# Two-layer adaptive-norm decoder trunk with gated dense and sparse attention

A Trainium2 kernel in raw Bass, and a series of changes to it. Each change is traced through the code, then its result is given.

The kernel runs two decoder layers over 256 tokens, each with a mixer of gated attention heads and a gated FFN. The sync engine streams weight units into `raw`; the scalar engine makes `w_hi`, the vector engine subtracts to make `w_lo`, and the tensor engine sums three products for each pair. Modulation tables are built from pieces of `w_ada`, which `add_pieces` accumulates on the vector engine and the Pool engine reduces across partitions. Layer 0's first scale and shift come instead from eight blocks of `ada_first`, which pass through the three slots of `first_at`. Every engine runs its own program, and counted semaphores order exchanges between engines as well as many dependent steps on one engine.

## The inputs

The reference program's inputs, by name, type and shape:

~~~text
x: float32 [1, 256, 1024]
c: float32 [1, 1024]
positions: int32 [1, 256]
w_ada: float32 [2, 1024, 6144]
b_ada: float32 [2, 6144]
g_pre_mix: float32 [2, 1024]
g_post_mix: float32 [2, 1024]
w_in: float32 [2, 1024, 7240]
w_out: float32 [2, 1024, 1024]
g_pre_ffn: float32 [2, 1024]
g_post_ffn: float32 [2, 1024]
w_gate: float32 [2, 1024, 2816]
w_up: float32 [2, 1024, 2816]
w_down: float32 [2, 2816, 1024]
~~~

## The kernel

This version passes the check below. Parts that the changes do not touch are left out, as marked.

~~~python
from contextlib import ExitStack
import numpy as np
import concourse.bass as bass
from concourse import mybir
P = 128
D = 1024
SEQ = 256
DEPTH = 2
TT = SEQ // P
KT = D // P
DH = 128
HALF = DH // 4 // 2
IH, IDH = 8, 64
IHALF = IDH // 4 // 2
FF = 2816
N_TOP = SEQ // 4
THETA = 500000.0
EPS = 1e-6
NEG = -1e30
TAKEN = -3e38
SCALE = DH ** -0.5
KV_HEADS = 2
UNIT = 2048
SMALL = IDH + IH
HALF_QI = IH * IDH // 2
FIRST_COLS = (SMALL + HALF_QI, HALF_QI)
N_CHUNK = 15
FIRST_HEAD = 3
HEAD_CHUNKS = ([(False, h) for h in range(4)] + [(True, 0), (False, 4), (True, 2), (False, 5)]
               + [(True, 4), (False, 6), (True, 6), (False, 7)])
N_FF = FF // 256
OUT_UNIT = 1 + 2 * (N_CHUNK - 1)
FFN_UNIT = OUT_UNIT + KT // 2
UNITS = FFN_UNIT + 3 * N_FF
RAW, RING = 3, 5
PIECE = 1024
PARTS = 6
ADA_RING = 2
FIRST_RING = 3
FIRST_ORDER = ((0, False), (0, True), (1, False), (1, True), (2, False), (3, False), (2, True), (4, False),
               (5, False), (6, False), (3, True), (7, False), (4, True))
N_CONST = P + 3 * P + HALF
# ... lines 43 to 45 left out
ALU = mybir.AluOpType
ACT = mybir.ActivationFunctionType
SH1, SC1, GT1, SH2, SC2, GT2 = range(6)
def up_unit(j):
    return FFN_UNIT + (3 * j - 1 if j else 0)
def down_unit(j):
    return FFN_UNIT + (3 * j + 4 if j < N_FF - 1 else 3 * j + 2)
def chunk_units(l, c):
    if c > 1:
        return [2 * c - 1, 2 * c]
    return ([0, 2], [1])[c] if l == 0 else ([0, 1], [2])[c]
def unit_cols(l, u):
    return KT // 2 * FIRST_COLS[0] if u in chunk_units(l, 0) else UNIT
def two_pi_parts():
    rest, parts = 2 * np.pi, []
    for low in (9, 21, 33, 45):
        part = np.floor(rest * 2.0 ** low) / 2.0 ** low
        parts.append(float(part))
        rest -= part
    return parts
RSQRT_BITS = float(0x5F3759DF - 2 ** 22 - 2 ** 31)
NEWTON = 3
ROUND = 1.5 * 2.0 ** 23
PI_IN = 3.1415925
SPLITS = {2: [u + RING for u in (0, 1, 2)], 3: [u + RING for u in (3, 4)]} \
    | {s: [u + RING for u in chunk_units(0, s - 1)] for s in range(4, N_CHUNK + 1)} \
    | {N_CHUNK + 1: [OUT_UNIT + RING], N_CHUNK + 2: [OUT_UNIT + 1 + RING]}
MADE = [p for l in range(DEPTH) for p in (
    (l, GT1), (l, SC2), (l, SH2), (l, GT2), (l + 1, SC1), (l + 1, SH1))][:PARTS * DEPTH - 2]
MIX_PIECES = {1: (2, 0)} | {s: (1, 1) for s in (2, 3, 4)} | {s: (1, 0) for s in (5, 6, 7)} \
    | {s: (1, 1) for s in range(8, 14)} | {14: (1, 0)}
FIRST_PIECES = MIX_PIECES | {1: (0, 0), 9: (2, 1), 13: (2, 1)}
MIX_TABLES = ((8, 12), (5, 11))
def mix_pieces(l, s):
    return (MIX_PIECES if l else FIRST_PIECES).get(s, (0, 0))
TOP_STEPS = range(5, 5 + N_TOP // 16)
def ffn_pieces(l):
    if l + 1 < DEPTH:
        return (2, 3, 3, 2, 3, 2, 3, 2, 2, 2, 0), (4, 8)
    return (1, 1, 1, 1, 1, 1, 1, 1, 0, 0, 0), (9,)
def up_splits(j):
    ahead = [OUT_UNIT + 2 + RING, OUT_UNIT + 3 + RING] if j == 0 else [down_unit(j - 2) + RING] if j > 1 else []
    return ahead, [up_unit(j) + RING, up_unit(j) + 1 + RING]
FIRST_SPLIT = (0, 1, 3, 6)
FIRST_FILL = (30, 4, 4)
MIXER_FILL, FFN_FILL, TURN_FILL = 16, 23, 4
TURN_AT = 7
NORMS = [(-1, False, "x", t) for t in range(TT)] + [n for l in range(DEPTH) for n in (
    (l, mid, of, t) for mid in (True, False) for t in range(TT) for of in ("yx" if mid or l + 1 < DEPTH else "y"))]
OWN_NORMS = [n for n, (l, _, of, t) in enumerate(NORMS) if of == "x"]
POOL_NORMS = [n for n in range(len(NORMS)) if n not in OWN_NORMS]
def last_norm(n):
    return max((m for m in range(n) if NORMS[m][3] == NORMS[n][3]), default=None)
ATTENDED = [(dsa, h + b) for dsa, h in HEAD_CHUNKS for b in range(1 + dsa)]
HEADS = len(ATTENDED)
def hybrid_decoder_trunk(nc, x_in, c_in, pos_in, const_in, c_row, cols_in, ada_first, w_ada, b_ada, gains, w_stream, out):
    with ExitStack() as ctx:
        def sb(name, shape, dt=F32):
            return ctx.enter_context(nc.sbuf_tensor(name, shape, dt))
        def sem(name):
            return ctx.enter_context(nc.semaphore(name))
        ps = ctx.enter_context(nc.psum_tensor("ps", [P, 8, 512], F32))
        QKT, SCO, PTB, OUT = 4, 5, 6, 7
# ... lines 109 to 144 left out
        ident = const[:, 0:P]
        causal = const[:, P:4 * P]
        inv_freq = const[:, 4 * P:4 * P + HALF]
        ones = sb("ones", [P, P])
        pos = sb("pos", [P, TT], I32)
        cT = sb("cT", [P, KT])
        cs = sb("cs", [P, KT])
        cols = sb("cols", [P, 3, KT])
        first_scale = sb("first_scale", [P, KT])
        first_shift = sb("first_shift", [P, 2, KT])
        posf = sb("posf", [P, TT])
        ang = sb("ang", [P, 7, TT, HALF])
        cos_t = sb("cos_t", [P, TT, 2 * HALF])
        sin_t = sb("sin_t", [P, TT, 2 * HALF])
        icos_t = sb("icos_t", [P, TT, 2 * IHALF])
        isin_t = sb("isin_t", [P, TT, 2 * IHALF])
        wis = sb("wis", [P, TT, IH])
        gtmp = kiT[:, :].rearrange("p (t n) -> p t n", t=TT)
        max8 = sb("max8", [P, 2, 8])
# ... lines 164 to 220 left out
        s_av = sem("head_out")
        s_turn = sem("act_turned")
        s_y = sem("sublayer_out")
        s_up = sem("up_projected")
        s_c_row = sem("c_row_landed")
        s_c_rows = sem("silu_c_rows")
        s_mod = sem("first_scale_summed_and_x_turned")
        s_xn = sem("x_normed")
        s_first_sh = sem("first_shift_summed")
        s_first_cols = sem("first_scale_and_shift_ready")
        s_first_h = sem("first_h_made")
        s_first_hi = sem("first_hi_split")
        s_first_lo = sem("first_lo_split")
        N_MM, N_ROPE, N_QT, N_TURN, N_SPLIT = 2 * N_CHUNK, N_CHUNK, N_CHUNK - 2, 12 + 2 * N_FF, 12 + 2 * N_FF
        first_at = (mixed[:, :, :].rearrange("p t n -> p (t n)"),
                    wide_t[:, 0:2, :].rearrange("p t n -> p (t n)"), wide_t[:, 2:4, :].rearrange("p t n -> p (t n)"))
        def piece_at(n):
            return ada[:, n % ADA_RING, :], s_ada[n % ADA_RING], 16 * (n // ADA_RING + 1)
        def mm_no(c, t):
            return 2 * t + c + 1 if c < 2 else 2 * c + t + 1
        def turn_no(kind, i):
            return {"h1": -4, "mix": 0, "h2": 4, "m": 8}[kind] + i + 1
        def is_head(c):
            return FIRST_HEAD <= c < N_CHUNK
        def is_pair(c):
            return is_head(c) and HEAD_CHUNKS[c - FIRST_HEAD][0]
        def vhead(c, b=0):
            dsa, h = HEAD_CHUNKS[c - FIRST_HEAD]
            return ATTENDED.index((dsa, h + b))
        def last_head(c):
            return vhead(c, 1 if is_pair(c) else 0)
# ... lines 252 to 254 left out
        N_USED = len(used_units[0])
# ... lines 256 to 265 left out
        def wait_rstd(eng, n):
            if n in OWN_NORMS:
                eng.wait_ge(s_own_rstd, OWN_NORMS.index(n) + 1)
            else:
                eng.wait_ge(s_rstd, POOL_NORMS.index(n) + 1)
        def wait_multiplied(eng, U):
            l, u = U // UNITS, U % UNITS
            if u in used_units[l]:
                eng.wait_ge(s_used, l * N_USED + used_units[l].index(u) + 1)
            elif u < OUT_UNIT:
                c = [chunk_units(l, c)[-1] for c in range(N_CHUNK)].index(u)
# ... lines 277 to 281 left out
            else:
                j = [up_unit(j) + 1 for j in range(N_FF)].index(u)
                eng.wait_ge(s_up, 2 * (l * N_FF + j) + 2)
        block = ctx.enter_context(nc.Block())
        @block.sync
        def _(sp):
            pieces = [0]
            def load_unit(l, u):
                U = l * UNITS + u
                if U >= DEPTH * UNITS:
                    return
                if U >= RAW:
                    sp.wait_ge(s_lo, U - RAW + 1)
                n = unit_cols(U // UNITS, U % UNITS)
                sp.dma_start(raw[:, U % RAW, 0:n], w_stream[U // UNITS, U % UNITS, :, 0:n]).then_inc(s_raw[U % RAW], 16)
            def load_pieces(count):
                for _ in range(count):
                    n = pieces[0]
                    l, part = MADE[n // KT]
                    dst, landed, _ = piece_at(n)
                    if n >= ADA_RING:
                        sp.wait_ge(s_adause, n - ADA_RING + 1)
                    k = n % KT
                    sp.dma_start(dst, w_ada[l, k * P:(k + 1) * P, part * D:(part + 1) * D]).then_inc(landed, 16)
                    pieces[0] += 1
            sp.dma_start(cT[:], c_in).then_inc(s_c, 16)
            sp.dma_start(x[:, :, :], x_in).then_inc(s_x, 16)
            sp.dma_start(c_rows, c_row.broadcast_to([P, D])).then_inc(s_c_row, 16)
            sp.dma_start(const[:], const_in).then_inc(s_const, 16)
            sp.dma_start(pos[:], pos_in).then_inc(s_const, 16)
            sp.dma_start(cols[:, :, :], cols_in).then_inc(s_cols, 16)
            for i, is_unit in FIRST_ORDER:
                if is_unit:
                    load_unit(0, i)
                    continue
                if i >= FIRST_RING:
                    sp.wait_ge(s_mod, i - FIRST_RING + 1)
                    sp.wait_ge(s_first_sh, i - FIRST_RING + 1)
                sp.dma_start(first_at[i % FIRST_RING], ada_first[i, :, :]).then_inc(s_first[i % FIRST_RING], 16)
            for l in range(DEPTH):
                if l:
                    for u in range(RAW, RING):
                        load_unit(l, u)
                    load_pieces(sum(mix_pieces(l, 1)))
                for s in range(2, N_CHUNK + 3):
                    for half in range(2):
                        for u in SPLITS[s][:-1] if half == 0 else SPLITS[s][-1:]:
                            load_unit(l, u)
                        load_pieces(mix_pieces(l, s)[half])
                for j in range(N_FF):
                    ahead, behind = up_splits(j)
                    many = ffn_pieces(l)[0][j]
                    for u in ahead:
                        load_unit(l, u)
                    load_pieces(max(many - 2, 0))
                    load_unit(l, behind[0])
                    load_pieces(min(many, 1))
                    load_unit(l, behind[1])
                    load_pieces(many > 1)
            for t in range(TT):
                for i in range(2):
# ... lines 343 to 345 left out
            sp.wait_ge(s_out, 2 * 16 * TT)
        @block.gpsimd
        def _(pool):
            links = [0]
            def link(ins):
                ins.then_inc(s_pool, 1)
                links[0] += 1
                pool.wait_ge(s_pool, links[0])
            zeroed = [0]
            def seed(buf, l, part, landed):
                nc.gpsimd.memset(buf[:, :], 0.0).then_inc(s_zero, 1)
                zeroed[0] += 1
                pool.wait_ge(s_zero, zeroed[0])
                pool.dma_start(buf[0:1, :], b_ada[l:l + 1, part * D:(part + 1) * D]).then_inc(landed, 16)
            def reduce(n, i):
                pool.wait_ge(s_adause, KT * (n + 1))
                nc.gpsimd.partition_all_reduce(acc[:, :], tables[i][:, :], P, bass.bass_isa.ReduceOp.add).then_inc(s_reduced, 1)
                pool.wait_ge(s_reduced, n + 1)
            def finish(n, i, l, which):
                reduce(n, i)
                pool.dma_start(tables[i][:, :], gains[which, l:l + 1, :].broadcast_to([P, D])).then_inc(s_gain, 16)
            def finish_shift(n, done):
                reduce(n, 2)
                nc.gpsimd.tensor_copy(shift_t[:, :], acc[:, :]).then_inc(s_shift, 1)
                pool.wait_ge(s_shift, done)
# ... lines 371 to 446 left out
        def _(act):
            def split_hi(l, u):
                U = l * UNITS + u
# ... lines 450 to 504 left out
            def copy_qkT(l, c):
                act.wait_ge(s_qT, l * N_QT + c - 1)
                if c == 2:
                    nc.scalar.activation(kbT[:, :], ps[:, QKT, :], ACT.Copy).then_inc(s_qkT, 1)
                    return
                if c > FIRST_HEAD:
                    act.wait_ge(s_sco, l * HEADS + last_head(c - 1) + 1)
                nc.scalar.activation(qkT[:, :], ps[:, QKT, :], ACT.Copy).then_inc(s_qkT, 1)
            def copy_index(l):
                act.wait_ge(s_iT, l * 3 + 1)
                nc.scalar.activation(kiT[:, :], ps[:, OUT, 0:SEQ], ACT.Copy).then_inc(s_iqk, 1)
                for i, bank in enumerate((QKT, PTB)):
                    act.wait_ge(s_iT, l * 3 + 2 + i)
                    nc.scalar.activation(region[:, 512 * i:512 * i + 512], ps[:, bank, :], ACT.Copy).then_inc(s_iqk, 1)
            def rectify(l, i):
                act.wait_ge(s_logit, 4 * l + i + 1)
# ... lines 521 to 525 left out
            def act_hi(l, kind, i, dst, src):
                act.wait_ge(s_turn, l * N_TURN + turn_no(kind, i))
                nc.scalar.activation(dst, src, ACT.Copy).then_inc(s_act_hi, 1)
            def h_hi(l, kind, t):
                for i in range(2):
                    act_hi(l, kind, 2 * t + i, t_hi[:, 4 * i:4 * i + 4, t * P:(t + 1) * P],
                           ps[:, PTB + i, :].rearrange("p (k n) -> p k n", k=4))
            def mix_hi(l, i):
                act_hi(l, "mix", i, m_hi[:, i % 2, :, :], ps[:, QKT, :].rearrange("p (k n) -> p k n", k=2))
            def m_hi_split(l, j, t):
                if j > 1:
                    wait_multiplied(act, l * UNITS + down_unit(j - 2))
                act_hi(l, "m", 2 * j + t, m_hi[:, j % 2, :, t * P:(t + 1) * P],
                       ps[:, PTB + t, 0:256].rearrange("p (k n) -> p k n", k=2))
# ... lines 540 to 556 left out
            def border(l, mid):
                to, kind = (l, "h2") if mid else (l + 1, "h1")
                own = [n for n, norm in enumerate(NORMS) if norm[:2] == (l, mid)]
                for n in own:
                    if l >= 0 and NORMS[n][2:] == ("x", 1):
                        h_hi(to, kind, 0)
                    sum_squares(n)
                if l >= 0 and to < DEPTH:
                    h_hi(to, kind, 1)
            def first_hi(k):
# ... lines 567 to 569 left out
                nc.scalar.activation(ffn_m[:, k % 2, :], ps[:, QKT + k % 4, 0:SEQ], ACT.Identity,
                                     bias=first_shift[:, 1, k:k + 1], scale=first_scale[:, k:k + 1]).then_inc(s_first_h, 1)
                act.wait_ge(s_first_h, k + 1)
                nc.scalar.activation(t_hi[:, k, :], ffn_m[:, k % 2, :], ACT.Copy).then_inc(s_first_hi, 1)
            act.wait_ge(s_c, 16)
            nc.scalar.activation(cs[:, :], cT[:, :], ACT.Silu).then_inc(s_cs, 1)
            sum_squares(0)
            act.wait_ge(s_c_row, 16)
            nc.scalar.activation(c_rows, c_rows, ACT.Silu).then_inc(s_c_rows, 1)
            for k in range(KT):
                if k in FIRST_SPLIT:
# ... lines 581 to 586 left out
            for l in range(DEPTH):
# ... lines 588 to 624 left out
                for j in range(N_FF):
# ... lines 626 to 630 left out
                    for t in range(TT):
                        if t:
                            for u in ahead[1:]:
                                split_hi(l, u)
                        act.wait_ge(s_up, 2 * (l * N_FF + j) + t + 1)
                        n = l * N_FF + j
                        if n:
                            act.wait_ge(s_m, 2 * n + t - 1)
                        nc.scalar.activation(ffn_s[:, t, :], ps[:, QKT + t, 0:256], ACT.Silu).then_inc(s_silu, 1)
                    m_hi_split(l, j, 0)
                    split_hi(l, behind[0])
# ... lines 642 to 646 left out
        def _(dve):
            links = [0]
            def link(ins):
                ins.then_inc(s_dve, 1)
                links[0] += 1
                dve.wait_ge(s_dve, links[0])
            def split_lo(l, u):
                U = l * UNITS + u
                if U >= DEPTH * UNITS:
                    return
                n = unit_cols(U // UNITS, U % UNITS)
                dve.wait_ge(s_hi, U + 1)
                nc.vector.tensor_tensor(w_lo[:, U % RING, 0:n], raw[:, U % RAW, 0:n],
                                        w_hi[:, U % RING, 0:n].bitcast(F32), ALU.subtract).then_inc(s_lo, 1)
            pieces = [0]
            def add_pieces(many):
                for _ in range(many):
                    m = pieces[0]
                    k, part = m % KT, m // KT
                    buf = tables[part % 3]
                    if k == 0:
                        dve.wait_ge(s_bias[part % 3], 16 * (part // 3 + 1))
                    src, landed, count = piece_at(m)
                    dve.wait_ge(landed, count)
                    if m:
                        dve.wait_ge(s_adause, m)
                    nc.vector.scalar_tensor_tensor(out=buf[:, :], in0=src, scalar=cs[:, k:k + 1],
                                                   in1=buf[:, :], op0=ALU.mult, op1=ALU.add).then_inc(s_adause, 1)
                    pieces[0] += 1
            def first_rms():
                tiles = [(rms[:, t, 0:1], rstd[:, t:t + 1], rms[:, t, 1:2], ssq[:, t:t + 1]) for t in range(TT)]
                done = [0, 0]
                def linked(t, ins):
                    ins.then_inc(s_dve, 1)
                    links[0] += 1
                    done[t] = links[0]
                for t, (u, y, e, sq) in enumerate(tiles):
                    linked(t, nc.vector.tensor_scalar(u, sq, EPS, 0.5, ALU.add, ALU.mult))
                for t, (u, y, e, sq) in enumerate(tiles):
                    dve.wait_ge(s_dve, done[t])
                    linked(t, nc.vector.tensor_scalar(y.bitcast(I32), u.bitcast(I32), -0.5, RSQRT_BITS, ALU.mult, ALU.add))
                for step in range(NEWTON):
                    for t, (u, y, e, sq) in enumerate(tiles):
# ... lines 690 to 694 left out
                        if step < NEWTON - 1:
                            linked(t, ins)
                        else:
                            ins.then_inc(s_own_rstd, 1)
            def first_h(k):
                block = first_at[k % FIRST_RING]
                dve.wait_ge(s_first[k % FIRST_RING], 16 * (k // FIRST_RING + 1))
                if k:
                    dve.wait_ge(s_first_sh, k)
                nc.vector.tensor_tensor_reduce(junk, block[:, D:], c_rows, 1.0, 0.0, ALU.mult, ALU.add,
                                               first_shift[:, 0, k:k + 1]).then_inc(s_first_sh, 1)
                dve.wait_ge(s_mod, k + 1)
                nc.vector.tensor_scalar(first_scale[:, k:k + 1], ps[:, QKT + k % 4, SEQ:SEQ + 1], cols[:, 1, k:k + 1],
                                        cols[:, 0, k:k + 1], ALU.add, ALU.mult)
                dve.wait_ge(s_first_sh, k + 1)
                nc.vector.tensor_tensor(first_shift[:, 1, k:k + 1], first_shift[:, 0, k:k + 1], cols[:, 2, k:k + 1],
                                        ALU.add).then_inc(s_first_cols, 1)
            def first_lo(k):
                dve.wait_ge(s_first_hi, k + 1)
                nc.vector.tensor_tensor(t_lo[:, k, :], ffn_m[:, k % 2, :], t_hi[:, k, :].bitcast(F32),
                                        ALU.subtract).then_inc(s_first_lo, 1)
            def make_table(n):
                table, extra = ((gate_t, 0.0), (scale_t, 1.0))[(n - 1) % 2]
                dve.wait_ge(s_gain, 16 * n)
                nc.vector.scalar_tensor_tensor(out=table[:, :], in0=acc[:, :], scalar=extra, in1=table[:, :],
                                               op0=ALU.add, op1=ALU.mult).then_inc(s_table, 1)
            def rotate(src, dst, heads, width, cos, sin, done):
                half = width // 2
                a = rope_a[:, 0:TT * heads * width].rearrange("p (t h w) -> p t h w", t=TT, h=heads)
                b = rope_b[:, 0:TT * heads * width].rearrange("p (t h w) -> p t h w", t=TT, h=heads)
# ... lines 725 to 763 left out
            def mask_scores(l, v):
                n = l * HEADS + v
                dve.wait_ge(s_sco, n + 1)
                if n:
                    dve.wait_ge(s_exp, n)
                m = keep if ATTENDED[v][0] else causal
                for t, cols in enumerate((slice(0, P), slice(P, 3 * P))):
                    ins = nc.vector.tensor_tensor_reduce(sx[:, cols], ps[:, SCO, cols], m[:, cols], -SCALE, 3e38,
                                                         ALU.add, ALU.min, nmax[:, v % 2, t:t + 1])
                ins.then_inc(s_ttr, 1)
            def gate_head(l, c, b):
                v = vhead(c, b)
                dsa, h = ATTENDED[v]
                merge = any(other == h for _, other in ATTENDED[:v])
                gates = pj[:, c % 3, :, (128 + 256 * b if dsa else 384):][:, :, 0:P]
                dve.wait_ge(s_exp, l * HEADS + v + 1)
                nc.vector.reciprocal(rinv[:, :], rsum[:, v % 2, :])
                link(nc.vector.tensor_scalar(gates, gates, 0.5, 0.5, ALU.mult, ALU.add))
                dve.wait_ge(s_av, l * HEADS + v + 1)
                cols = slice(h * DH, (h + 1) * DH)
                for t in range(TT):
                    dst = gtmp[:, t, :] if merge else mixed[:, t, cols]
                    ins = nc.vector.scalar_tensor_tensor(out=dst, in0=ps[:, OUT, t * P:(t + 1) * P],
                                                         scalar=rinv[:, t:t + 1], in1=gates[:, t, :],
                                                         op0=ALU.mult, op1=ALU.mult)
                if merge:
                    link(ins)
                    ins = nc.vector.tensor_tensor(mixed[:, :, cols], mixed[:, :, cols], gtmp, ALU.add)
                ins.then_inc(s_gated, 1)
                dve.wait_ge(s_gated, l * HEADS + v + 1)
# ... lines 794 to 805 left out
            def take_top(last):
                for t, cols in enumerate((slice(0, P), slice(P, 3 * P))):
                    ins = nc.vector.max(max8[:, t, :], score[:, cols])
                link(ins)
                for t, cols in enumerate((slice(0, P), slice(P, 3 * P))):
                    ins = nc.vector.match_replace(score[:, cols], max8[:, t, :], score[:, cols], TAKEN)
                link(ins)
                if last:
                    link(nc.vector.tensor_scalar(keep[:, :], score[:, :], 0.5 * TAKEN, NEG, ALU.is_gt, ALU.mult))
                    link(nc.vector.tensor_tensor(keep[:, :], keep[:, :], causal, ALU.add))
            def act_lo(l, kind, i, dst, src, hi):
                dve.wait_ge(s_act_hi, l * N_SPLIT + turn_no(kind, i))
                nc.vector.tensor_tensor(dst, src, hi.bitcast(F32), ALU.subtract).then_inc(s_act_lo, 1)
            def h_lo(l, kind, t):
                for i in range(2):
                    at = (slice(None), slice(4 * i, 4 * i + 4), slice(t * P, (t + 1) * P))
                    act_lo(l, kind, 2 * t + i, t_lo[at], ps[:, PTB + i, :].rearrange("p (k n) -> p k n", k=4), t_hi[at])
            def mix_lo(l, i):
                at = (slice(None), i % 2, slice(None), slice(None))
                act_lo(l, "mix", i, m_lo[at], ps[:, QKT, :].rearrange("p (k n) -> p k n", k=2), m_hi[at])
            def m_lo_split(l, j, t):
                at = (slice(None), j % 2, slice(None), slice(t * P, (t + 1) * P))
                act_lo(l, "m", 2 * j + t, m_lo[at], ps[:, PTB + t, 0:256].rearrange("p (k n) -> p k n", k=2), m_hi[at])
            def scaled(t):
                nc.vector.tensor_tensor(hbuf[:, t, :], x[:, t, :], scale_t[:, :], ALU.mult).then_inc(s_dve, 1)
                links[0] += 1
                made[t] = links[0]
            def normed(l, mid, t):
# ... lines 834 to 839 left out
                for i in range(2):
                    cols = slice(512 * i, 512 * i + 512)
                    shift = shift_t[:, cols]
                    nc.vector.scalar_tensor_tensor(out=hbuf[:, t, cols], in0=hbuf[:, t, cols],
                                                   scalar=rstd[:, t:t + 1], in1=shift,
                                                   op0=ALU.mult, op1=ALU.add).then_inc(s_h, 1)
            def gated(l, mid, t):
                dve.wait_ge(s_sq, NORMS.index((l, mid, "y", t)) + 1)
                nc.vector.tensor_tensor(hbuf[:, t, :], ps[:, 2 * t:2 * t + 2, :].rearrange("p b n -> p (b n)"),
                                        gate_t[:, :], ALU.mult).then_inc(s_dve, 1)
                links[0] += 1
                made[t] = links[0]
            def added(l, mid, t):
                wait_rstd(dve, NORMS.index((l, mid, "y", t)))
                dve.wait_ge(s_dve, made[t])
                if not mid and l + 1 == DEPTH:
                    for i in range(2):
                        cols = slice(512 * i, 512 * i + 512)
                        nc.vector.scalar_tensor_tensor(out=x[:, t, cols], in0=hbuf[:, t, cols], scalar=rstd[:, t:t + 1],
                                                       in1=x[:, t, cols], op0=ALU.mult, op1=ALU.add).then_inc(s_final, 1)
                    return
                nc.vector.scalar_tensor_tensor(out=x[:, t, :], in0=hbuf[:, t, :], scalar=rstd[:, t:t + 1],
                                               in1=x[:, t, :], op0=ALU.mult, op1=ALU.add).then_inc(s_xup, 1)
                dve.wait_ge(s_xup, 4 * l + (0 if mid else 2) + t + 1)
            made = [0, 0]
            def border(l, mid):
                to, kind = (l, "h2") if mid else (l + 1, "h1")
                more = to < DEPTH
                gated(l, mid, 0)
                added(l, mid, 0)
                if more:
                    dve.wait_ge(s_table, 4 * l + (2 if mid else 4))
                    scaled(0)
                    dve.wait_ge(s_shift, 2 * l + (1 if mid else 2))
                    normed(l, mid, 0)
                gated(l, mid, 1)
                if more:
                    h_lo(to, kind, 0)
                added(l, mid, 1)
                if more:
                    scaled(1)
                    normed(l, mid, 1)
                    h_lo(to, kind, 1)
            nc.vector.memset(ones[:, :], 1.0).then_inc(s_ones, 1)
            dve.wait_ge(s_ones, 1)
            dve.wait_ge(s_x, 16)
            nc.vector.tensor_tensor_reduce(junk, x[:, 1, :], x[:, 1, :], 1.0 / D, 0.0, ALU.mult, ALU.add,
                                           ssq[:, 1:2]).then_inc(s_sq, 1)
            dve.wait_ge(s_cols, 16)
            link(nc.vector.tensor_scalar(cols[:, 1, :], cols[:, 1, :], 1.0, None, ALU.add))
            dve.wait_ge(s_sq, TT)
            first_rms()
# ... lines 892 to 895 left out
            for k in range(KT):
                first_h(k)
                if k in FIRST_SPLIT:
                    split_lo(0, FIRST_SPLIT.index(k))
                first_lo(k)
            split_lo(0, RING - 1)
            for l in range(DEPTH):
                if l:
                    for u in range(RAW, RING):
                        split_lo(l, u)
                    add_pieces(sum(mix_pieces(l, 1)))
                for s in range(2, N_CHUNK + 1):
                    if is_head(s - 2):
                        mask_scores(l, vhead(s - 2))
                    if s == 2:
                        rope(l, 0)
                    if s - 1 < N_CHUNK:
                        rope(l, s - 1)
                    if s in (3, 4):
                        add_index(l, 2 * (s - 3))
                    if is_head(s - 3):
                        gate_head(l, s - 3, 0)
                    for u in SPLITS[s][:-1]:
                        split_lo(l, u)
                    add_pieces(mix_pieces(l, s)[0])
                    if s in TOP_STEPS:
                        take_top(False)
                    if is_pair(s - 3):
                        gate_head(l, s - 3, 1)
                    if is_pair(s - 2):
                        mask_scores(l, vhead(s - 2, 1))
                    if s in (3, 4):
                        add_index(l, 2 * (s - 3) + 1)
                    if s in TOP_STEPS:
                        take_top(s == TOP_STEPS[-1])
                    if s < N_CHUNK:
                        split_lo(l, SPLITS[s][-1])
                    if s >= N_CHUNK - 1:
                        mix_lo(l, s - N_CHUNK + 1)
                    add_pieces(mix_pieces(l, s)[1])
                    if s in MIX_TABLES[l]:
                        make_table(4 * l + MIX_TABLES[l].index(s) + 1)
                c = N_CHUNK - 1
                mask_scores(l, vhead(c))
                gate_head(l, c - 1, 0)
                gate_head(l, c - 1, 1)
                split_lo(l, SPLITS[N_CHUNK][-1])
                mix_lo(l, 2)
                gate_head(l, c, 0)
                mix_lo(l, 3)
                split_lo(l, SPLITS[N_CHUNK + 1][0])
                split_lo(l, SPLITS[N_CHUNK + 2][0])
                border(l, True)
                for j in range(N_FF):
                    ahead, behind = up_splits(j)
                    many = ffn_pieces(l)[0][j]
                    for u in ahead[:1]:
                        split_lo(l, u)
                    add_pieces(max(many - 2, 0))
                    if j == 1:
                        m_lo_split(l, 0, 1)
                    for t in range(TT):
                        if t:
                            for u in ahead[1:]:
                                split_lo(l, u)
                        dve.wait_ge(s_silu, 2 * (l * N_FF + j) + t + 1)
                        if j:
                            dve.wait_ge(s_turn, l * N_TURN + turn_no("m", 2 * (j - 1) + t))
                        nc.vector.tensor_tensor(ffn_m[:, t, :], ffn_s[:, t, :], ps[:, QKT + t, 256:512],
                                                ALU.mult).then_inc(s_m, 1)
                    m_lo_split(l, j, 0)
                    split_lo(l, behind[0])
                    add_pieces(min(many, 1))
                    if j:
                        m_lo_split(l, j, 1)
                    split_lo(l, behind[1])
                    add_pieces(many > 1)
                    if j in ffn_pieces(l)[1]:
                        make_table(4 * l + 3 + ffn_pieces(l)[1].index(j))
                border(l, False)
        @block.tensor
        def _(pe):
            def product(dst, hi, lo, w_h, w_l, first, last):
                nc.tensor.matmul(dst, hi, w_h, start=first, stop=False)
                nc.tensor.matmul(dst, hi, w_l, start=False, stop=False)
                return nc.tensor.matmul(dst, lo, w_h, start=False, stop=last)
            def project(l, c, t, between=None):
                units = chunk_units(l, c)
                cols = FIRST_COLS[c] if c < 2 else 512
                bank = (c % 2) + 2 * t
                if c < 2:
                    pe.wait_ge(s_xup, 4 * l - 1 + t)
# ... lines 988 to 992 left out
                for k in range(KT):
                    if c == 0 and k % 4 == 0:
                        pe.wait_ge(s_act_lo, l * N_SPLIT + turn_no("h1", 2 * t + k // 4))
                    U = l * UNITS + units[k // per]
# ... lines 997 to 1006 left out
            def down(l, u, t, hi, lo, first, last, between=None):
                U = l * UNITS + u
# ... lines 1009 to 1021 left out
            def turn(dst, blocks, signal):
                for i, blk in enumerate(blocks):
                    ins = nc.tensor.transpose(dst[:, i * P:(i + 1) * P], blk, ident)
                ins.then_inc(signal, 1)
# ... lines 1026 to 1057 left out
            def scores(l, c, b):
# ... lines 1059 to 1069 left out
                nc.tensor.matmul(ps[:, SCO, 0:P], q[:, 0:P], k[:, 0:P], start=True, stop=True)
                nc.tensor.matmul(ps[:, SCO, P:3 * P], q[:, P:SEQ], k, start=True, stop=True).then_inc(s_sco, 1)
            def turn_prob(l, v):
                n = l * HEADS + v
# ... lines 1074 to 1079 left out
            def weigh_values(l, c, b):
# ... lines 1081 to 1087 left out
                val = vb[:, :, kv * DH:(kv + 1) * DH] if dsa else pj[:, c % 3, :, 256:384]
                nc.tensor.matmul(ps[:, OUT, 0:P], probT[:, 0:P], val[:, 0, :], start=True, stop=True)
                nc.tensor.matmul(ps[:, OUT, P:2 * P], probT[:, P:2 * P], val[:, 0, :], start=True, stop=False)
                nc.tensor.matmul(ps[:, OUT, P:2 * P], probT[:, 2 * P:3 * P], val[:, 1, :],
                                 start=False, stop=True).then_inc(s_av, 1)
            def fill(bank, stationary, moving, cols, count):
                for _ in range(count):
                    nc.tensor.matmul(ps[:, bank, 0:cols], stationary, moving, start=True, stop=True)
            def first_block(k):
                block, bank = first_at[k % FIRST_RING], QKT + k % 4
                pe.wait_ge(s_first[k % FIRST_RING], 16 * (k // FIRST_RING + 1))
                if k > 3:
                    pe.wait_ge(s_first_h, k - 3)
                for i in range(KT):
                    nc.tensor.matmul(ps[:, bank, SEQ:SEQ + 1], block[:, i * P:(i + 1) * P], cs[:, i:i + 1],
                                     start=i == 0, stop=i == KT - 1)
                if k == 0:
                    pe.wait_ge(s_xn, TT)
                turn(ps[:, bank, :], [hbuf[:, t, k * P:(k + 1) * P] for t in range(TT)], s_mod)
            def first_product(c, t, k):
                units = chunk_units(0, c)
                cols = FIRST_COLS[c]
                per = KT // len(units)
                u = units[k // per]
                pe.wait_ge(s_lo, u + 1)
                pe.wait_ge(s_first_lo, k + 1)
                a = (k % per) * cols
                ins = product(ps[:, c + 2 * t, 0:cols], t_hi[:, k, t * P:(t + 1) * P], t_lo[:, k, t * P:(t + 1) * P],
                              w_hi[:, u % RING, a:a + cols], w_lo[:, u % RING, a:a + cols], k == 0, k == KT - 1)
                if k == KT - 1:
                    ins.then_inc(s_mm, 1)
                elif t == 1 and k == per - 1:
                    ins.then_inc(s_used, 1)
            def first_products(k, chunks):
                for t in range(TT):
                    for c in chunks:
                        first_product(c, t, k)
            def first_phase():
                pe.wait_ge(s_ones, 1)
                fill(2, ones[:, :], ones[:, :], P, FIRST_FILL[0])
                pe.wait_ge(s_cs, 1)
                pe.wait_ge(s_const, 32)
                first_block(0)
                fill(3, ones[:, :], ones[:, :], P, FIRST_FILL[1])
                first_block(1)
                fill(3, ones[:, :], ones[:, :], P, FIRST_FILL[2])
                first_products(0, (0,))
                first_block(2)
                first_products(1, (0,))
                first_products(0, (1,))
                first_products(1, (1,))
                for k in range(3, KT):
                    first_block(k)
                    first_products(k - 1, (0, 1))
                first_products(KT - 1, (0, 1))
            def turn_mixed(l, i):
# ... lines 1144 to 1146 left out
                if i:
                    pe.wait_ge(s_act_lo, l * N_SPLIT + turn_no("mix", i - 1))
                turn(ps[:, QKT, :],
                     [mixed[:, t, (2 * i + k) * P:(2 * i + k + 1) * P] for k in range(2) for t in range(TT)], s_turn)
            def out_unit(l, i, t, between=None):
                pe.wait_ge(s_act_lo, l * N_SPLIT + turn_no("mix", i))
                if i == 0:
                    pe.wait_ge(s_pj, l * N_MM + mm_no(N_CHUNK - 1, t))
                down(l, OUT_UNIT + i, t, m_hi[:, i % 2], m_lo[:, i % 2], i == 0, i == KT // 2 - 1, between)
            def up(l, j, t, between=None):
                if j:
                    pe.wait_ge(s_m, 2 * (l * N_FF + j - 1) + t + 1)
                for k in range(KT):
                    if j == 0 and k % 4 == 0:
                        pe.wait_ge(s_act_lo, l * N_SPLIT + turn_no("h2", 2 * t + k // 4))
                    U = l * UNITS + up_unit(j) + k // 4
# ... lines 1163 to 1172 left out
            def turn_m(l, j, t):
                pe.wait_ge(s_m, 2 * (l * N_FF + j) + t + 1)
                pe.wait_ge(s_act_lo, l * N_SPLIT + (turn_no("m", 2 * (j - 1) + t) if j else turn_no("h2", 2 + t)))
                turn(ps[:, PTB + t, :], [ffn_m[:, t, k * P:(k + 1) * P] for k in range(2)], s_turn)
# ... lines 1177 to 1248 left out
_INS = ("x_in", "c_in", "pos_in", "const_in", "c_row", "cols_in", "ada_first", "w_ada", "b_ada", "gains", "w_stream")
def laid_out(x, c, positions, w_ada, b_ada, g_pre_mix, g_post_mix, w_in, w_out, g_pre_ffn, g_post_ffn,
# ... lines 1251 to 1261 left out
    for l in range(DEPTH):
        def put(u, rows):
            k = rows.shape[0] // P
            flat = rows.reshape(k, P, -1).transpose(1, 0, 2).reshape(P, -1)
            stream[l, u, :, :flat.shape[1]] = flat
        for n in range(N_CHUNK):
# ... lines 1268 to 1271 left out
        for i in range(KT // 2):
            put(OUT_UNIT + i, w_out[l][256 * i:256 * i + 256])
        for j in range(N_FF):
            both = np.concatenate([w_gate[l][:, 256 * j:256 * j + 256], w_up[l][:, 256 * j:256 * j + 256]], axis=1)
            for i in range(2):
                put(up_unit(j) + i, both[i * 512:(i + 1) * 512])
            put(down_unit(j), w_down[l][256 * j:256 * j + 256])
    part = lambda a, i: f(a)[0][..., i * D:(i + 1) * D]
    column = lambda a: a.reshape(KT, P).T
    ada_first = np.concatenate([
        part(w_ada, SC1).reshape(KT, P, KT, P).transpose(2, 1, 0, 3).reshape(KT, P, D),
        part(w_ada, SH1).reshape(D, KT, P).transpose(1, 2, 0)], axis=2)
    const = np.zeros((P, N_CONST), np.float32)
    const[:, 0:P] = np.eye(P)
    past = np.arange(P)[None, :] <= np.arange(P)[:, None]
    const[:, P:2 * P] = np.where(past, 0.0, NEG)
    const[:, 3 * P:4 * P] = np.where(past, 0.0, NEG)
    const[:, 4 * P:] = (THETA ** (-np.arange(HALF) / HALF)).astype(np.float32)
    return {
        "x_in": f(x).reshape(TT, P, D).transpose(1, 0, 2),
        "c_in": f(c).reshape(KT, P).T,
        "pos_in": f(positions).reshape(TT, P).T,
        "const_in": const,
        "c_row": np.ascontiguousarray(f(c)).reshape(1, D),
        "cols_in": np.stack([column(f(g_pre_mix)[0]), column(part(b_ada, SC1)), column(part(b_ada, SH1))], axis=1),
        "ada_first": ada_first,
        "w_ada": f(w_ada),
        "b_ada": f(b_ada),
        "gains": np.stack([f(g_pre_mix), f(g_post_mix), f(g_pre_ffn), f(g_post_ffn)]),
        "w_stream": stream,
    }
def kernel(**inputs):
# ... lines 1304 to 1307 left out
    args = [nc.dram_tensor(n, arrays[n].shape, mybir.dt.from_np(arrays[n].dtype), kind="ExternalInput").ap() for n in _INS]
    out = nc.dram_tensor("out", (TT, P, D), F32, kind="ExternalOutput").ap()
# ... lines 1310 to 1313 left out
~~~

## The check

Each version is built for the chip and then run in the instruction-level simulator with its race detector on. The run must end, and the outputs must be finite and agree with the reference within bounds. A version can fail by a data race (a PSUM bank conflict among them), a semaphore race, a deadlock, NaN or inf, wrong values, a read of memory that it has not written, or a refusal by the build. The simulator fills memory that was never written with NaN and refuses most reads of bytes that still belong to an earlier tile.

## Change 1, to the kernel above

~~~diff
--- before.py
+++ after.py
@@ -87,6 +87,7 @@
     ahead = [OUT_UNIT + 2 + RING, OUT_UNIT + 3 + RING] if j == 0 else [down_unit(j - 2) + RING] if j > 1 else []
     return ahead, [up_unit(j) + RING, up_unit(j) + 1 + RING]
 FIRST_SPLIT = (0, 1, 3, 6)
+ON_PE = 5
 FIRST_FILL = (30, 4, 4)
 MIXER_FILL, FFN_FILL, TURN_FILL = 16, 23, 4
 TURN_AT = 7
@@ -151,7 +152,7 @@
         cs = sb("cs", [P, KT])
         cols = sb("cols", [P, 3, KT])
         first_scale = sb("first_scale", [P, KT])
-        first_shift = sb("first_shift", [P, 2, KT])
+        first_shift = sb("first_shift", [P, 3, KT])
         posf = sb("posf", [P, TT])
         ang = sb("ang", [P, 7, TT, HALF])
         cos_t = sb("cos_t", [P, TT, 2 * HALF])
@@ -227,6 +228,7 @@
         s_mod = sem("first_scale_summed_and_x_turned")
         s_xn = sem("x_normed")
         s_first_sh = sem("first_shift_summed")
+        s_first_sc = sem("first_scale_summed_on_dve")
         s_first_cols = sem("first_scale_and_shift_ready")
         s_first_h = sem("first_h_made")
         s_first_hi = sem("first_hi_split")
@@ -701,10 +703,15 @@
                 dve.wait_ge(s_first[k % FIRST_RING], 16 * (k // FIRST_RING + 1))
                 if k:
                     dve.wait_ge(s_first_sh, k)
+                if k >= ON_PE:
+                    nc.vector.tensor_tensor_reduce(junk, block[:, 0:D], c_rows, 1.0, 0.0, ALU.mult, ALU.add,
+                                                   first_shift[:, 2, k:k + 1]).then_inc(s_first_sc, 1)
+                    dve.wait_ge(s_first_sc, k - ON_PE + 1)
                 nc.vector.tensor_tensor_reduce(junk, block[:, D:], c_rows, 1.0, 0.0, ALU.mult, ALU.add,
                                                first_shift[:, 0, k:k + 1]).then_inc(s_first_sh, 1)
                 dve.wait_ge(s_mod, k + 1)
-                nc.vector.tensor_scalar(first_scale[:, k:k + 1], ps[:, QKT + k % 4, SEQ:SEQ + 1], cols[:, 1, k:k + 1],
+                scale_sum = ps[:, QKT + k % 4, SEQ:SEQ + 1] if k < ON_PE else first_shift[:, 2, k:k + 1]
+                nc.vector.tensor_scalar(first_scale[:, k:k + 1], scale_sum, cols[:, 1, k:k + 1],
                                         cols[:, 0, k:k + 1], ALU.add, ALU.mult)
                 dve.wait_ge(s_first_sh, k + 1)
                 nc.vector.tensor_tensor(first_shift[:, 1, k:k + 1], first_shift[:, 0, k:k + 1], cols[:, 2, k:k + 1],
@@ -1095,12 +1102,13 @@
                     nc.tensor.matmul(ps[:, bank, 0:cols], stationary, moving, start=True, stop=True)
             def first_block(k):
                 block, bank = first_at[k % FIRST_RING], QKT + k % 4
-                pe.wait_ge(s_first[k % FIRST_RING], 16 * (k // FIRST_RING + 1))
                 if k > 3:
                     pe.wait_ge(s_first_h, k - 3)
-                for i in range(KT):
-                    nc.tensor.matmul(ps[:, bank, SEQ:SEQ + 1], block[:, i * P:(i + 1) * P], cs[:, i:i + 1],
-                                     start=i == 0, stop=i == KT - 1)
+                if k < ON_PE:
+                    pe.wait_ge(s_first[k % FIRST_RING], 16 * (k // FIRST_RING + 1))
+                    for i in range(KT):
+                        nc.tensor.matmul(ps[:, bank, SEQ:SEQ + 1], block[:, i * P:(i + 1) * P], cs[:, i:i + 1],
+                                         start=i == 0, stop=i == KT - 1)
                 if k == 0:
                     pe.wait_ge(s_xn, TT)
                 turn(ps[:, bank, :], [hbuf[:, t, k * P:(k + 1) * P] for t in range(TT)], s_mod)
@@ -1279,7 +1287,8 @@
     part = lambda a, i: f(a)[0][..., i * D:(i + 1) * D]
     column = lambda a: a.reshape(KT, P).T
     ada_first = np.concatenate([
-        part(w_ada, SC1).reshape(KT, P, KT, P).transpose(2, 1, 0, 3).reshape(KT, P, D),
+        np.concatenate([part(w_ada, SC1).reshape(KT, P, KT, P).transpose(2, 1, 0, 3).reshape(KT, P, D)[:ON_PE],
+                        part(w_ada, SC1).reshape(D, KT, P).transpose(1, 2, 0)[ON_PE:]], axis=0),
         part(w_ada, SH1).reshape(D, KT, P).transpose(1, 2, 0)], axis=2)
     const = np.zeros((P, N_CONST), np.float32)
     const[:, 0:P] = np.eye(P)
~~~

For blocks from `ON_PE` on, the scale sum moves from matmuls on the tensor engine to a reduction in `first_h`, with those blocks of `ada_first` laid out to suit. Two things are to be checked: whether each slot of `first_at` is reloaded only after its last reader has finished, and whether the re-laid rows multiplied by `c_rows` give the same per-partition sums in `first_shift[:, 2, k:k + 1]`.

`first_at` has three slots, and the sync loop loads block `i`, from 3 to 7, behind `sp.wait_ge(s_mod, i - FIRST_RING + 1)` and `sp.wait_ge(s_first_sh, i - FIRST_RING + 1)`. The blocks overwritten there are 0 to 4, all below `ON_PE`. Their `s_mod` increment sits on a transpose behind the eight matmuls, and the Trainium skill's TensorE page says that matmuls complete in program order. For blocks 5 to 7, `dve.wait_ge(s_first_sc, k - ON_PE + 1)` stands between the two reductions, so `s_first_sh` covers both reads and `junk` is rewritten in order.

For those blocks `.reshape(D, KT, P).transpose(1, 2, 0)` puts weight [i, 128k + p] at partition p, column i. `c_rows` holds silu(c)[i] in every partition, so row 2 receives the sum over 1024 inputs for output 128k + p.

The matmul layout sums weight [128i + p, 128k + n] against `cs[p, i]`, which is silu(c)[128i + p]: the same sum. `[:ON_PE]` gives five blocks and `[ON_PE:]` three. The reader `tensor_scalar` is issued after the `s_first_sc` wait.

Verdict: it passes the check.

Result: the version passed the check.

## Change 2, on top of change 1

~~~diff
--- before.py
+++ after.py
@@ -152,7 +152,7 @@
         cs = sb("cs", [P, KT])
         cols = sb("cols", [P, 3, KT])
         first_scale = sb("first_scale", [P, KT])
-        first_shift = sb("first_shift", [P, 3, KT])
+        first_shift = sb("first_shift", [P, 2, KT])
         posf = sb("posf", [P, TT])
         ang = sb("ang", [P, 7, TT, HALF])
         cos_t = sb("cos_t", [P, TT, 2 * HALF])
@@ -705,12 +705,12 @@
                     dve.wait_ge(s_first_sh, k)
                 if k >= ON_PE:
                     nc.vector.tensor_tensor_reduce(junk, block[:, 0:D], c_rows, 1.0, 0.0, ALU.mult, ALU.add,
-                                                   first_shift[:, 2, k:k + 1]).then_inc(s_first_sc, 1)
+                                                   first_shift[:, 1, k:k + 1]).then_inc(s_first_sc, 1)
                     dve.wait_ge(s_first_sc, k - ON_PE + 1)
                 nc.vector.tensor_tensor_reduce(junk, block[:, D:], c_rows, 1.0, 0.0, ALU.mult, ALU.add,
                                                first_shift[:, 0, k:k + 1]).then_inc(s_first_sh, 1)
                 dve.wait_ge(s_mod, k + 1)
-                scale_sum = ps[:, QKT + k % 4, SEQ:SEQ + 1] if k < ON_PE else first_shift[:, 2, k:k + 1]
+                scale_sum = ps[:, QKT + k % 4, SEQ:SEQ + 1] if k < ON_PE else first_shift[:, 1, k:k + 1]
                 nc.vector.tensor_scalar(first_scale[:, k:k + 1], scale_sum, cols[:, 1, k:k + 1],
                                         cols[:, 0, k:k + 1], ALU.add, ALU.mult)
                 dve.wait_ge(s_first_sh, k + 1)
~~~

The scale sum of the later blocks is put in row 1 of `first_shift` instead of a third row, and the buffer shrinks to two rows. Two things are to be checked: whether `tensor_scalar` reads the scale sum before the closing `tensor_tensor` overwrites that column, and whether `first_hi` reads row 1 only once `s_first_cols` says the shift is there.

For `k` of 5 and above, three instructions of the vector engine now touch `first_shift[:, 1, k:k + 1]`: the scale reduction writes it, `tensor_scalar` reads it through `scale_sum`, and the closing `tensor_tensor` writes the shift over it. `tensor_scalar` carries no `then_inc`. The wait in front of the overwrite is `dve.wait_ge(s_first_sh, k + 1)`, and `s_first_sh` is incremented by the shift reduction, issued before `tensor_scalar`.

At `k` = 5 the sixth increment of `s_first_sh` can therefore arrive while `tensor_scalar` has yet to read. No semaphore says that the read is over when the overwrite starts. Program order does not replace it: the Trainium skill's VectorE page lets a Vector instruction that is not held start before the one in front has finished. For `k` below 5 the scale sum comes from `ps`, so block 5 is the first conflict.

`s_first_cols` is incremented by the overwriting `tensor_tensor` itself, so its count does mark the shift as present. The conflict lies earlier, as an unordered write after a read of `first_shift`, which is a data race.

Verdict: it fails with a data race.

Result: the version failed with a data race.

~~~text
RaceCondition: Single-core race (core 0)
WRITE(first_shift) without proper synchronization with prior op READ(first_shift) which is DVE instruction #55, but this WRITE is only synchronized with DVE instructions through #54.
Prior Instruction I-2271 : DVE TensorScalarPtr wait:S[first_scale_summed_and_x_turned]>=6 out=[dt.float32@first_scale_set+5:[[8, 128], [1, 1]]] in=[dt.float32@first_shift_set+13:[[16, 128], [1, 1]], dt.float32@cols_set+13:[[24, 128], [1, 1]], dt.float32@cols_set+5:[[24, 128], [1, 1]]] op0=AluOpType.add reverse0=False op1=AluOpType.mult reverse1=False apply_transpose=False is_tensor_scalar_addr=False is_scalar_tensor_tensor=False is_tensor_tensor_scan=False negate_second_output=False 
[cut]
~~~

## Change 3, to the kernel above

~~~diff
--- before.py
+++ after.py
@@ -74,10 +74,7 @@
     (l, GT1), (l, SC2), (l, SH2), (l, GT2), (l + 1, SC1), (l + 1, SH1))][:PARTS * DEPTH - 2]
 MIX_PIECES = {1: (2, 0)} | {s: (1, 1) for s in (2, 3, 4)} | {s: (1, 0) for s in (5, 6, 7)} \
     | {s: (1, 1) for s in range(8, 14)} | {14: (1, 0)}
-FIRST_PIECES = MIX_PIECES | {1: (0, 0), 9: (2, 1), 13: (2, 1)}
-MIX_TABLES = ((8, 12), (5, 11))
-def mix_pieces(l, s):
-    return (MIX_PIECES if l else FIRST_PIECES).get(s, (0, 0))
+MIX_TABLES = (5, 11)
 TOP_STEPS = range(5, 5 + N_TOP // 16)
 def ffn_pieces(l):
     if l + 1 < DEPTH:
@@ -322,12 +319,15 @@
                 if l:
                     for u in range(RAW, RING):
                         load_unit(l, u)
-                    load_pieces(sum(mix_pieces(l, 1)))
+                    load_pieces(sum(MIX_PIECES[1]))
                 for s in range(2, N_CHUNK + 3):
+                    if s == 3 and l == 0:
+                        load_pieces(sum(MIX_PIECES[1]))
                     for half in range(2):
                         for u in SPLITS[s][:-1] if half == 0 else SPLITS[s][-1:]:
                             load_unit(l, u)
-                        load_pieces(mix_pieces(l, s)[half])
+                        if s in MIX_PIECES:
+                            load_pieces(MIX_PIECES[s][half])
                 for j in range(N_FF):
                     ahead, behind = up_splits(j)
                     many = ffn_pieces(l)[0][j]
@@ -903,7 +903,7 @@
                 if l:
                     for u in range(RAW, RING):
                         split_lo(l, u)
-                    add_pieces(sum(mix_pieces(l, 1)))
+                    add_pieces(sum(MIX_PIECES[1]))
                 for s in range(2, N_CHUNK + 1):
                     if is_head(s - 2):
                         mask_scores(l, vhead(s - 2))
@@ -917,7 +917,8 @@
                         gate_head(l, s - 3, 0)
                     for u in SPLITS[s][:-1]:
                         split_lo(l, u)
-                    add_pieces(mix_pieces(l, s)[0])
+                    if s in MIX_PIECES:
+                        add_pieces(MIX_PIECES[s][0])
                     if s in TOP_STEPS:
                         take_top(False)
                     if is_pair(s - 3):
@@ -932,9 +933,12 @@
                         split_lo(l, SPLITS[s][-1])
                     if s >= N_CHUNK - 1:
                         mix_lo(l, s - N_CHUNK + 1)
-                    add_pieces(mix_pieces(l, s)[1])
-                    if s in MIX_TABLES[l]:
-                        make_table(4 * l + MIX_TABLES[l].index(s) + 1)
+                    if s in MIX_PIECES:
+                        add_pieces(MIX_PIECES[s][1])
+                    if s == 2 and l == 0:
+                        add_pieces(sum(MIX_PIECES[1]))
+                    if s in MIX_TABLES:
+                        make_table(4 * l + MIX_TABLES.index(s) + 1)
                 c = N_CHUNK - 1
                 mask_scores(l, vhead(c))
                 gate_head(l, c - 1, 0)
~~~

Layer 0 takes its piece counts from `MIX_PIECES`, with the two pieces of step 1 done between steps 2 and 3, and both layers use one `MIX_TABLES`. Two things are to be checked: whether `load_pieces` and `add_pieces` keep the same piece order without a circular wait, and whether every `make_table` call comes after the additions that its `s_gain` count depends on.

On the sync engine layer 0 loads one piece in each half of step 2, two more where `s == 3 and l == 0`, then the counts of steps 3 to 14: 24 in all. The vector engine adds one per half of step 2, two at the end of that step, then the same counts. Both engines go through units 5 and 6, piece 0, unit 7, pieces 1, 2 and 3, unit 8, and on. `load_unit` for U waits for the split of U - 3, and piece n waits for the addition of piece n - 2. Every wait reaches back to an earlier entry of the shared order, so no circle closes.

`reduce` waits for `KT * (n + 1)` additions before `finish` sends a gain. In layer 0, step 5 has made 9 additions where `make_table(1)` depends on 8, and step 11 has made 19 where `make_table(2)` depends on 16.

Layer 1 starts from 48 additions: 57 against 56 at step 5, 67 against 64 at step 11. Each `make_table` call stands behind its step's additions, and the FFN's schedule is untouched.

Verdict: it passes the check.

Result: the version passed the check.

## Change 4, to the kernel above

~~~diff
--- before.py
+++ after.py
@@ -327,7 +327,8 @@
                     for half in range(2):
                         for u in SPLITS[s][:-1] if half == 0 else SPLITS[s][-1:]:
                             load_unit(l, u)
-                        load_pieces(mix_pieces(l, s)[half])
+                        if s in MIX_PIECES:
+                            load_pieces(MIX_PIECES[s][half])
                 for j in range(N_FF):
                     ahead, behind = up_splits(j)
                     many = ffn_pieces(l)[0][j]
~~~

The sync engine's mixer loop takes its piece counts from `MIX_PIECES` in both layers, while the vector engine keeps `mix_pieces`. Two things are to be checked: whether each piece that `add_pieces` awaits in layer 0 is loaded without the sync engine first needing a later `s_lo`, and whether the loads and additions stay matched through the change of layer.

In layer 0 the sync loop now loads 6 pieces in steps 2 to 4, 3 in steps 5 to 7, 12 in steps 8 to 13 and 1 in step 14: 22, numbered 0 to 21. The vector engine still uses `FIRST_PIECES`, with `(2, 1)` at steps 9 and 13. It has added 20 by step 12, then takes pieces 20 and 21, splits unit 29, and asks for piece 22 in the second half of step 13.

Piece 22 needs `s_ada[0]` at 16 * 12 = 192, and the eleven even pieces loaded give 176. The sync engine loads it only in the FFN's `j` = 0, behind the units of steps 14 to 17 and three FFN units. Unit 33, the last of `SPLITS[15]`, waits for `s_lo` at 33 - 3 + 1 = 31.

The vector engine has split units 0 to 29, so `s_lo` is 30. Unit 30 belongs to `SPLITS[14]` and is split in step 14, behind the wait for piece 22. The vector engine waits for a piece behind unit 33, and the sync engine waits for a split behind that piece. The circle closes before the change of layer.

Verdict: it deadlocks.

Result: the version deadlocked.

~~~text
DeadlockException: Deadlock detected!
simulate(): machine quiescent with 9 timeline(s) still parked — deadlock:
  Core 0: DVE waits for SP, SP waits for DVE.
  Core 0: DVE is stuck at I-2778 (EventSemaphore, just before kernel.py:674): ada_landed0 (Sem106) is 176 and must be >= 192. SP I-194 (DMACopy, kernel.py:305) would add 16, but comes 6 instructions after I-182, where SP is stuck; 27 more instructions would add to it.
  Core 0: SP is stuck at I-182 (DMACopy, kernel.py:296): lo_split (Sem137) is 30 and must be >= 31. DVE I-2806 (TensorTensor, kernel.py:660) would add 1, but comes 23 instructions after I-2778, where DVE is stuck; 101 more instructions would add to it.
[cut]
~~~

## Change 5, to the kernel above

~~~diff
--- before.py
+++ after.py
@@ -917,7 +917,8 @@
                         gate_head(l, s - 3, 0)
                     for u in SPLITS[s][:-1]:
                         split_lo(l, u)
-                    add_pieces(mix_pieces(l, s)[0])
+                    if s in MIX_PIECES:
+                        add_pieces(MIX_PIECES[s][0])
                     if s in TOP_STEPS:
                         take_top(False)
                     if is_pair(s - 3):
~~~

The vector engine's first `add_pieces` call in each mixer step takes its count from `MIX_PIECES` in both layers; the other calls keep `mix_pieces`. Two things are to be checked: whether layer 0 adds enough pieces before `border(l, True)` for the `s_shift` count awaited there, and whether the sync engine's loads can proceed past their `s_adause` waits.

`MIX_PIECES` has 1 in the first half of steps 9 and 13, where `FIRST_PIECES` has 2. Layer 0's additions become 6 for steps 2 to 4, 3 for steps 5 to 7, 12 for steps 8 to 13 and 1 for step 14. That is 22, since nothing is added before step 2 when `l` is 0. The shift table is the third part of `MADE`, so `finish_shift` calls `reduce` with `n` 2, and the Pool engine waits there for `s_adause` at `KT * (n + 1)` = 24.

In `border(0, True)` the vector engine depends on the Pool engine: `added` goes through `wait_rstd` to `s_rstd`, and then comes the wait for `s_shift` at 1. `s_shift` rises only after that `reduce`, and so does `s_rstd` if the Pool engine's program, left out here, has the `reduce` ahead of that norm; either way the vector engine stops in this border. Only `add_pieces` increments `s_adause`, and its next calls are in the FFN loop, behind this border.

The sync engine loads 24 pieces in the mixer; piece 23 needs 22 additions and passes. Piece 24, in the FFN, needs 23 and stops. So the vector engine waits on the Pool engine, which waits for two additions behind the vector engine's own wait: a deadlock.

Verdict: it deadlocks.

Result: the version deadlocked.

~~~text
DeadlockException: Deadlock detected!
simulate(): machine quiescent with 33 timeline(s) still parked — deadlock:
  core 0 I-1246: parked on SemWait { wait: SyncWait { sync_type: semaphore, id: 144, ant_name: Some("x_updated"), wait_mode: sem_ge_imm, wait_value: Some(1), wait_reg: None }, receive_overhead_ns: 4 }
  core 0 I-198: parked on SemWait { wait: SyncWait { sync_type: semaphore, id: 147, ant_name: Some("ada_used"), wait_mode: sem_ge_imm, wait_value: Some(23), wait_reg: None }, receive_overhead_ns: 0 }
  core 0 I-2898: parked on SemWait { wait: SyncWait { sync_type: semaphore, id: 123, ant_name: Some("rstd_ready"), wait_mode: sem_ge_imm, wait_value: Some(1), wait_reg: None }, receive_overhead_ns: 11 }
[cut]
~~~

## Change 6, on top of change 3

~~~diff
--- before.py
+++ after.py
@@ -74,7 +74,10 @@
     (l, GT1), (l, SC2), (l, SH2), (l, GT2), (l + 1, SC1), (l + 1, SH1))][:PARTS * DEPTH - 2]
 MIX_PIECES = {1: (2, 0)} | {s: (1, 1) for s in (2, 3, 4)} | {s: (1, 0) for s in (5, 6, 7)} \
     | {s: (1, 1) for s in range(8, 14)} | {14: (1, 0)}
-MIX_TABLES = (5, 11)
+FIRST_PIECES = MIX_PIECES | {1: (0, 0), 9: (2, 1), 13: (2, 1)}
+MIX_TABLES = ((8, 12), (5, 11))
+def mix_pieces(l, s):
+    return (MIX_PIECES if l else FIRST_PIECES).get(s, (0, 0))
 TOP_STEPS = range(5, 5 + N_TOP // 16)
 def ffn_pieces(l):
     if l + 1 < DEPTH:
~~~

The definitions of `FIRST_PIECES` and `mix_pieces` return, and `MIX_TABLES` becomes a pair of tuples, while the loops stay as they were. Two things are to be checked: whether `s in MIX_TABLES` holds at the steps where `make_table` must run, and whether `s_table` reaches the count that `border(l, True)` awaits.

`MIX_TABLES` is now `((8, 12), (5, 11))`, while the loop still tests `if s in MIX_TABLES:` with an integer `s` from 2 to 15. The members are tuples, so the test is false at every step, and `make_table(1)` and `make_table(2)` are never issued. `mix_pieces` has no caller left.

The additions still run. Eight are made by step 4, so the Pool engine's `reduce` for part 0 passes and `finish` starts the DMA that puts the gains into the gate table and increments `s_gain`. The vector engine's wait on `s_gain` is the one inside `make_table`. `border(0, True)` opens with `gated(l, mid, 0)`, which waits for `s_sq` alone and then multiplies by `gate_t`. Nothing orders this read after the DMA's write, which is a data race. The product of gain and modulation was never formed either.

`s_table` stays at 0, although `border(l, True)` awaits 2 in layer 0, a wait that could not end. It stands behind `gated` and `added` of tile 0, so the unordered read of `gate_t` is met first.

Verdict: it fails with a data race.

Result: the version failed with a data race.

~~~text
RaceCondition: Single-core race (core 0)
READ(wide_t) without proper synchronization with prior op WRITE(wide_t) that updates gain_landed to 16, but this READ only waited on gain_landed >= 0. The prior op is SDMA packets on SWDGE queue 0 (qPoolDynamic) engines 0,1,2,3,4,5,6,7,8,9,10,11,12,13,14,15 (#3 on engine 0).
Prior Instruction I-582 :  PL DMACopy wait:S[modulation_reduced]>=1 out=[dt.float32@wide_t_set+2048:[[4096, 128], [1, 1024]]] in=[dt.float32@gains_set+2048:[[0, 128], [1, 1024]]] queue=qPoolDynamic mode=Copy oob_is_err=True cce_op=AluOpType.bypass single_packet=False ant_dge_precooked=False  update:S[gain_landed]+=16
[cut]
~~~
